# A change to a kernel

A Trainium2 kernel in raw Bass. Each change is traced through the code before it is run; then its result is given, and at the end why.

## The inputs

From the reference program:

~~~python
D_MODEL = 1024
BATCH = 1
SEQ = 512
DEPTH = 1
DEC_BATCH = 8
DEC_SEQ = 1
PAST_LEN = 4096
PAGE_SIZE = 128
CHUNK_A = 128
A_WIDTH = D_MODEL
A_HEADS = 8
A_HEAD_DIM = A_WIDTH // A_HEADS
B_HEADS = 4
B_KEY_DIM = D_MODEL // 2
B_VAL_DIM = D_MODEL
B_HK = B_KEY_DIM // B_HEADS
B_HV = B_VAL_DIM // B_HEADS
GATE_RANK = 16
GATE_NORMALIZER = 16.0
CHUNK_B = 64
N_MEM = 256
C_HEADS = 4
C_WIDTH = D_MODEL
C_HD = C_WIDTH // C_HEADS
N_BRANCH = 3
EPS = 1e-6
IN_SIZES = (A_WIDTH, A_WIDTH, A_WIDTH, B_KEY_DIM, B_KEY_DIM, B_VAL_DIM, GATE_RANK,
            B_VAL_DIM, C_WIDTH, C_WIDTH, N_BRANCH * D_MODEL)
IN_COLS = sum(IN_SIZES)
kernel_name = "gated_parallel_gmlp_gla_memxattn_step"
_drawn_inputs = setup_inputs
def setup_inputs(seed: int = 0) -> dict:
    key = jax.random.key(seed)
    ks = jax.random.split(key, 24)
    f32 = jnp.float32
    nrm = lambda k, shape, sc: jax.random.normal(k, shape, f32) * sc
    return {
        "x_prompt": nrm(ks[0], (BATCH, SEQ, D_MODEL), 1.0),
        "x_sample": nrm(ks[1], (DEC_BATCH, DEC_SEQ, D_MODEL), 1.0),
        "state_gla": nrm(ks[2], (DEPTH, DEC_BATCH, B_HEADS, B_HK, B_HV), 0.5),
        "cache_mem_k": nrm(ks[3], (DEPTH, DEC_BATCH, N_MEM, C_HEADS, C_HD), 1.0),
        "cache_mem_v": nrm(ks[4], (DEPTH, DEC_BATCH, N_MEM, C_HEADS, C_HD), 1.0),
        "mem_prompt": nrm(ks[5], (BATCH, N_MEM, D_MODEL), 1.0),
        "g_norm": 1.0 + nrm(ks[6], (DEPTH, D_MODEL), 0.05),
        "w_in": nrm(ks[7], (DEPTH, D_MODEL, IN_COLS), D_MODEL ** -0.5),
        "b_gate": nrm(ks[8], (DEPTH, N_BRANCH * D_MODEL), 0.1),
        "w_s": nrm(ks[9], (DEPTH, A_HEADS, CHUNK_A, CHUNK_A), CHUNK_A ** -0.5),
        "b_s": 1.0 + nrm(ks[10], (DEPTH, A_HEADS, CHUNK_A), 0.1),
        "ln_v_g": 1.0 + nrm(ks[11], (DEPTH, A_WIDTH), 0.05),
        "ln_v_b": nrm(ks[12], (DEPTH, A_WIDTH), 0.05),
        "w_g_up": nrm(ks[13], (DEPTH, GATE_RANK, B_KEY_DIM), GATE_RANK ** -0.5),
        "b_g": nrm(ks[14], (DEPTH, B_KEY_DIM), 0.1),
        "gn_g": 1.0 + nrm(ks[15], (DEPTH, B_HV), 0.05),
        "g_mem": 1.0 + nrm(ks[16], (DEPTH, D_MODEL), 0.05),
        "w_mem_kv": nrm(ks[17], (DEPTH, D_MODEL, 2 * C_WIDTH), D_MODEL ** -0.5),
        "w_branch": nrm(ks[18], (DEPTH, N_BRANCH, A_WIDTH, D_MODEL), A_WIDTH ** -0.5),
        "w_out": nrm(ks[19], (DEPTH, D_MODEL, D_MODEL), D_MODEL ** -0.5),
        "g_final": 1.0 + nrm(ks[20], (D_MODEL,), 0.05),
    }
def setup_inputs(seed=0):
    import zlib
    import numpy as np
    out = dict(_drawn_inputs(seed))
    spreads = {}
    factors = {'b_gate': 3.911, 'b_s': 2.957, 'gn_g': 4.042, 'cache_mem_k': 3.839, 'cache_mem_v': 3.033}
    for name, (base, spread) in spreads.items():
        noise = np.random.default_rng([zlib.crc32(name.encode()), seed]).standard_normal(out[name].shape)
        drawn = base * np.exp(spread * noise) if base else spread * noise
        out[name] = __import__('jax').numpy.asarray(drawn.astype(out[name].dtype))
    for name, factor in factors.items():
        out[name] = (out[name] * factor).astype(out[name].dtype)
    return out
~~~

## The kernel

This version passes the check below. Parts that the changes do not touch are left out, as marked.

~~~python
from contextlib import ExitStack
import concourse.bass as bass
from concourse import mybir
ALU = mybir.AluOpType
ACT = mybir.ActivationFunctionType
F32 = mybir.dt.float32
F32R = mybir.dt.float32r
AX_X = mybir.AxisListType.X
P = 128
D = 1024
KT = D // P
T = 512
NT = T // P
B = 8
TT = T + B
HALF = TT // 2
MEM = 256
MT = MEM // P
BH, BK, BV = 4, 128, 256
CH = 4
CD = 256
AH = 8
RANK = 16
SUB = 64
EPS = 1e-6
Q_SCALE = BK ** -0.5
C_SCALE = CD ** -0.5
# ... lines 28 to 38 left out
NAMES = ["K", "V", "QK", "BV", "BZ", "CQ", "GB", "AZ", "PB", "AV", "AU", "GA", "PA", "CZ", "GC", "PC", "OUT"]
BLK = {n: i for i, n in enumerate(NAMES)}
# ... lines 41 to 47 stand in the diff
    if isinstance(value, int) and value <= 0:
        return
# ... lines 50 to 52 left out
        for it in range(2):
# ... lines 54 to 57 left out
def bass_gated_parallel_step(nc, x_prompt, x_sample, state_gla, cache_mem_k, cache_mem_v,
# ... lines 59 to 65 left out
    scr_q = nc.dram_tensor("scr_q", [B, D], F32, kind="Internal").ap()
# ... lines 67 to 75 left out
    with ExitStack() as ctx:
        def sb(name, shape, dt=F32):
            return ctx.enter_context(nc.sbuf_tensor(name, shape, dt))
# ... lines 79 to 89 left out
        def sem(name):
            if name not in sems:
                sems[name] = ctx.enter_context(nc.semaphore(name))
            return sems[name]
        h_hi = sb("h_hi", [P, KT, TT], F32R)
        h_lo = sb("h_lo", [P, KT, TT], F32R)
        x_hi = sb("x_hi", [P, KT, TT], F32R)
        x_lo = sb("x_lo", [P, KT, TT], F32R)
        gate = sb("gate", [P, KT, TT])
        mz = sb("mz", [P, KT, TT])
# ... lines 100 to 104 left out
        (att, (tok,)) = overlay(
            [("k_hi", [P, 2, MEM], F32R), ("k_lo", [P, 2, MEM], F32R),
             ("v_hi", [P, MT, CD], F32R), ("v_lo", [P, MT, CD], F32R),
             ("pT_hi", [P, MT, T], F32R), ("pT_lo", [P, MT, T], F32R)],
            [("tok", [P, NT, D], F32)])
        k_hi, k_lo, v_hi, v_lo, pT_hi, pT_lo = att
        ((gd_hi, gd_lo, gd_raw), (work,)) = overlay(
            [("gd_hi", [P, KT, P], F32R), ("gd_lo", [P, KT, P], F32R), ("gd_raw", [P, KT, P], F32)],
            [("work", [P, 3840], F32)])
        state = sb("state", [P, BH, BV])
        stok = sb("stok", [B, D])
        ident = sb("ident", [P, P])
# ... lines 117 to 120 left out
        gnc = sb("gnc", [P, 2])
# ... lines 122 to 125 left out
        ocs = sb("ocs", [P, KT, B])
        w00 = sb("w00", [P, AH])
        ssq, rstd = small[:, 0:8], small[:, 8:16]
        cols = small[:, 16:24].rearrange("p (h c) -> p h c", c=2)
        e_last = small[:, 24:28]
        mx, nmx, den, rden = small[:, 28:32], small[:, 32:36], small[:, 36:40], small[:, 40:44]
# ... lines 132 to 136 left out
        dstat = small[:, 64:70]
        eps_col = small[:, 70:71]
        def piece(base, at, shape):
            n = 1
            for s in shape:
                n *= s
            v = base[:, at:at + n]
            if len(shape) == 2:
                v = v.rearrange("p (a b) -> p a b", b=shape[1])
            if len(shape) == 3:
                v = v.rearrange("p (a b c) -> p a b c", b=shape[1], c=shape[2])
            return v
        eb = piece(work, 0, (BH, P))
        enb = piece(work, 512, (BH, P))
        eB = piece(work, 1024, (BH, P))
        eBl = piece(work, 1536, (BH, P))
        e5 = piece(work, 2048, (BH, SUB))
# ... lines 154 to 156 left out
        on = piece(work, 0, (D,))
        tok_flat = tok[:, :, :].rearrange("p n d -> p (n d)")
        s_in = piece(tok_flat, 0, (2, BH, BV))
        v_bc = piece(tok_flat, 2048, (2, D))
# ... lines 161 to 167 stand in the diff
        lnb = piece(work, D, (D,))
        bs_bc = piece(work, 2 * D, (AH, P))
        mtmp = piece(work, 3 * D, (TT,))
        wsT = state[:, :, :].rearrange("p h v -> p (h v)").rearrange("p (h t) -> p h t", t=P)
        gate_flat = gate[:, :, :].rearrange("p k t -> p (k t)")
# ... lines 173 to 176 left out
        gdT = gate[0:RANK + 1, 7, :]
        mem_in = piece(gate_flat, 0, (MT, D))
# ... lines 179 to 193 stand in the diff
        prob = piece(work, 2048, (NT, MEM))
        gf_bc = piece(work, 0, (D,))
        junk2 = piece(work, D, (D,))
        mm = ctx.enter_context(nc.psum_tensor("mm", [P, 2, 2, 512], F32))
        p45 = ctx.enter_context(nc.psum_tensor("p45", [P, 2, 512], F32))
        p67 = ctx.enter_context(nc.psum_tensor("p67", [P, 2, 512], F32))
        p45_8 = p45[:, :, :].rearrange("p a (b c) -> p (a b) c", c=P)
        p67_8 = p67[:, :, :].rearrange("p a (b c) -> p (a b) c", c=P)
        p45_4 = p45[:, :, :].rearrange("p a (b c) -> p (a b) c", c=256)
        p67_4 = p67[:, :, :].rearrange("p a (b c) -> p (a b) c", c=256)
# ... lines 204 to 209 left out
        tr_used = sem("tr_used")
        stage_used = sem("stage_used")
        spilled = {n: [sem(f"{n}_spilled0"), sem(f"{n}_spilled1")] for n in ("K", "CQ")}
        block = ctx.enter_context(nc.Block())
        @block.sync
        def _(sp):
# ... lines 216 to 218 left out
            for name in NAMES:
                def body(it, g):
                    for s in range(2):
# ... lines 222 to 224 left out
                        src = source[name][:, bass.ds(it * 512 + 256 * s, 256)]
# ... lines 226 to 233 left out
        def _(pool):
            steps = [0]
            def link(*instructions):
                for ins in instructions:
                    ins.then_inc(sem("pool_link"), 1)
                steps[0] += len(instructions)
                pool.wait_ge(sem("pool_link"), steps[0])
# ... lines 241 to 247 left out
            link(*[pool.affine_select(out=tri[:, a, :], in_=tri[:, a, :], compare_op=ALU.is_ge, fill=0.0, base=0,
                                      pattern=[[1, P]], channel_multiplier=-1) for a in range(2)])
# ... lines 250 to 273 left out
            for b in range(B):
# ... lines 275 to 280 left out
                if b >= 1:
                    pool.wait_ge(sem("ss_ready"), BH * b)
                    pool.dma_start(st_sample[0, b - 1].rearrange("h k v -> k h v"), s_in[:, 1 - s]).then_inc(sem(f"ss_stored{1 - s}"), 16)
            pool.wait_ge(sem("ss_ready"), BH * B)
            pool.dma_start(st_sample[0, B - 1].rearrange("h k v -> k h v"), s_in[:, 1]).then_inc(sem("ss_stored1"), 16)
            pool.wait_ge(sem("state_ready"), NT)
            pool.dma_start(st_prompt[0, 0].rearrange("h k v -> k h v"), state[:, :, :]).then_inc(sem("st_stored"), 16)
            pool.wait_ge(sem("dq_ready"), 1)
# ... lines 289 to 298 stand in the diff
                pool.wait_ge(sem("ln_norm"), n + 1)
                link(pool.tensor_tensor(tok[:, n, :], tok[:, n, :], lng, ALU.mult))
# ... lines 301 to 326 stand in the diff
            pool.wait_ge(sem("kv_stored"), 32)
            for h in range(CH):
# ... lines 329 to 353 left out
        def _(act):
            A = nc.scalar.activation
            steps = [0]
            def link(*instructions):
                for ins in instructions:
                    ins.then_inc(sem("act_link"), 1)
                steps[0] += len(instructions)
                act.wait_ge(sem("act_link"), steps[0])
# ... lines 362 to 367 left out
            def square(rows, out, col):
                n = rows.shape[0]
                return A(out, rows, ACT.Square, accum_out=ssq[0:n, col:col + 1])
# ... lines 371 to 433 left out
            def hooks(name, c):
                if name == "K":
# ... lines 436 to 440 left out
                    elif c == 5:
                        act.wait_ge(sem("xsT_full"), 1)
                        A(h_hi[:, :, T:TT], hs[:, :, :], ACT.Copy).then_inc(sem("xT_hi"), 1)
                q = KT * (BLK[name] - BLK["BZ"]) + c
# ... lines 445 to 479 stand in the diff
                act.wait_ge(sem("z_done"), n + 1)
                link(A(gl, p67[:, 0, :], ACT.Abs))
                link(A(gl, gl, ACT.Exp, scale=-1.0))
                A(gl, gl, ACT.Ln, bias=1.0).then_inc(sem("zln"), 1)
# ... lines 484 to 496 stand in the diff
                if n >= 1:
                    gla_out_hi(n - 1)
                act.wait_ge(sem("o_done"), n + 1)
                for h in range(BH):
                    link(square(p67_4[:, h, :], on[:, h * BV:(h + 1) * BV], h))
                A(rstd[:, 0:BH], ssq[:, 0:BH], ACT.Sqrt, scale=1.0 / BV, bias=eps_col[:, :]).then_inc(sem("o_rt"), 1)
                act.wait_ge(sem("o_rs"), n + 1)
                for h in range(BH):
                    ins = A(on[:, h * BV:(h + 1) * BV], p67_4[:, h, :], ACT.Copy, scale=rden[:, h:h + 1])
                ins.then_inc(sem("on_ready"), 1)
# ... lines 507 to 509 left out
            def sample_gates():
# ... lines 511 to 513 left out
                A(zs, zs, ACT.Ln, bias=1.0).then_inc(sem("szln"), 1)
                act.wait_ge(sem("szg"), 1)
# ... lines 516 to 530 stand in the diff
                A(lstd[0:rows, :], mv[0:rows, 1:2], ACT.Sqrt, bias=eps_col[0:rows, :]).then_inc(sem("ln_rt"), 1)
            def decode_exp():
                act.wait_ge(sem("dmx"), 1)
                A(p32, p67[0:B * CH, 0, 0:MEM], ACT.Exp, scale=C_SCALE, bias=dstat[0:B * CH, 1:2],
# ... lines 535 to 540 stand in the diff
                A(x_hi[:, 2 * h:2 * h + 2, 0:T], q_raw, ACT.Copy).then_inc(sem("ap_hi"), 1)
                act.wait_ge(sem("att_loaded"), 48 * (h + 1))
                A(k_hi[:, :, :], k_raw, ACT.Copy).then_inc(sem("ap_hi"), 1)
                act.wait_ge(sem("att_loaded"), 48 * (h + 1))
# ... lines 545 to 550 stand in the diff
            def att_p(h):
                act.wait_ge(sem("apT_done"), h + 1)
                A(pT_hi[:, :, :], p67[:, :, :], ACT.Copy).then_inc(sem("apT_hi"), 1)
# ... lines 554 to 556 left out
            for name in NAMES:
# ... lines 558 to 574 left out
                if name == "PB":
                    for s in range(2):
                        act.wait_ge(spilled["CQ"][s], 16 * KT // 2)
                if name == "AV":
                    act.wait_ge(stage_used, ST["PB"] + KT)
                if name == "AU":
# ... lines 581 to 586 stand in the diff
                if name == "GC":
                    act.wait_ge(stage_used, ST["PA"] + KT)
                if name == "OUT":
                    act.wait_ge(stage_used, ST["PC"] + KT)
                def body(it, g):
# ... lines 592 to 597 stand in the diff
                            act.wait_ge(sem("merged"), c + (KT + 1))
                            A(h_hi[:, bass.ds(c, 1), :], mz[:, bass.ds(c, 1), :], ACT.Copy).then_inc(sem("m_hi"), 1)
# ... lines 600 to 610 left out
        def _(pe):
            MM, TRP = nc.tensor.matmul, nc.tensor.transpose
# ... lines 613 to 642 left out
            def hooks(name, c):
# ... lines 644 to 658 left out
                if 4 <= q <= 20:
                    n, step = divmod(q - 4, 4)
# ... lines 661 to 671 left out
                if name == "GB" and c == 4:
# ... lines 673 to 692 stand in the diff
                        ins = TRP(p45_8[:, h, :], ws_raw[:, h, :], ident[:, :])
# ... lines 694 to 708 stand in the diff
                        ins.then_inc(sem("apT_done"), 1)
                    if step == 2:
                        att_pv(h)
            def gla_z(n):
# ... lines 713 to 718 left out
                MM(p67[:, 0, :], gdT[:, n * P:(n + 1) * P], w_up, start=True, stop=True).then_inc(sem("z_done"), 1)
            def gla_cum(n):
                pe.wait_ge(sem("gl_ready"), n + 1)
                pe.wait_ge(sem("tri_ready"), 1)
                for h in range(BH):
# ... lines 724 to 735 stand in the diff
            def gla_out(n):
# ... lines 737 to 748 left out
            def gla_turn(n):
                pe.wait_ge(sem("on_ready"), n + 1)
                pe.wait_ge(sem("state_ready"), n + 1)
                for v in range(KT):
                    ins = TRP(p45_8[:, v, :], on[:, v * P:(v + 1) * P], ident[:, :])
                ins.then_inc(sem("onT_done"), 1)
# ... lines 755 to 762 stand in the diff
                    pe.wait_ge(sem("vn_ready"), NT)
                    pe.wait_ge(sem("vns_ready"), 1)
                    pe.wait_ge(sem("wsT_ready"), 1)
                if h >= 2:
                    pe.wait_ge(sem("mix_ready"), h - 1)
# ... lines 768 to 805 stand in the diff
                    for d in range(2):
                        q = [p[:, 2 * h + d, n * P:(n + 1) * P] for p in (x_hi, x_lo)]
# ... lines 808 to 854 left out
        def _(dve):
            V = nc.vector
            steps = [0]
            def link(ins):
                steps[0] += 1
                ins.then_inc(sem("dve_link"), 1)
                dve.wait_ge(sem("dve_link"), steps[0])
# ... lines 862 to 882 left out
                        V.tensor_copy(stok[:, cs], p67[0:B, j % 2, 0:P]).then_inc(sem("stok_in"), 1)
# ... lines 884 to 901 left out
            def hooks(name, c):
# ... lines 903 to 922 left out
                if 4 <= q <= 20:
                    n, step = divmod(q - 4, 4)
# ... lines 925 to 938 left out
                        gla_state(n)
# ... lines 940 to 978 stand in the diff
                    if step == 2:
                        dve.wait_ge(sem("apv_done"), h + 1)
                        dve.wait_ge(evac_done, first("CZ") + 2 * h + 2)
                        tc = t1[:, 2 * h:2 * h + 2, 0:T]
                        V.tensor_tensor(tc, p45[:, :, :], tc, ALU.mult).then_inc(sem("oc_full"), 1)
# ... lines 984 to 990 stand in the diff
                        V.tensor_tensor(x_lo[:, :, T:TT], t1[:, :, T:TT], f32(x_hi[:, :, T:TT]), ALU.subtract).then_inc(sem("oc_lo"), 1)
            def gla_gates(n):
                dve.wait_ge(sem("zln"), n + 1)
                V.scalar_tensor_tensor(out=gl, in0=p67[:, 0, :], scalar=0.0, in1=gl, op0=ALU.min,
                                       op1=ALU.subtract).then_inc(sem("gl_ready"), 1)
# ... lines 996 to 1008 stand in the diff
                link(V.scalar_tensor_tensor(out=ssb, in0=p45[:, 1, :].rearrange("p (h c) -> p h c", c=P), scalar=1.0 / TRI,
                                            in1=tri[:, 0:1, :].broadcast_to([P, BH, P]), op0=ALU.mult, op1=ALU.mult))
                V.tensor_copy(ssb[0:SUB, :, SUB:P], p67[0:SUB, 0, :].rearrange("p (h c) -> p h c", c=P)[:, :, SUB:P]).then_inc(sem("ssb_ready"), 1)
# ... lines 1012 to 1042 left out
            def sample_state(b):
                s = b % 2
                dve.wait_ge(sem(f"ss_loaded{s}"), 32 * (b // 2 + 1))
                if b == 0:
                    dve.wait_ge(sem("egs_ready"), 1)
                    dve.wait_ge(sem("sqk_taken"), 1)
                else:
                    dve.wait_ge(sem("ss_ready"), BH * b)
                for h in range(BH):
                    V.tensor_scalar(tmp_kv[:, h, :], v_bc[:, s, h * BV:(h + 1) * BV], ksT[:, h, b:b + 1], None, ALU.mult).then_inc(sem("tmp_kv"), 1)
                for h in range(BH):
                    dve.wait_ge(sem("tmp_kv"), BH * b + h + 1)
                    V.scalar_tensor_tensor(out=s_in[:, s, h, :], in0=s_in[:, s, h, :], scalar=egs[:, h, b:b + 1],
                                           in1=tmp_kv[:, h, :], op0=ALU.mult, op1=ALU.add).then_inc(sem("ss_ready"), 1)
            def layer_norm(n):
                rows, r = (tok[:, n, :], P) if n < NT else (stok[:, :], B)
                if n == 0:
                    dve.wait_ge(tr_used, TR["AV"] + KT)
                    dve.wait_ge(sem("stok_in"), 2 * KT)
                for a in range(2):
                    link(V.bn_stats(stats[0:r, a, :], rows[:, a * 512:(a + 1) * 512]))
                V.bn_aggr(mv[0:r, :], stats[0:r, :, :]).then_inc(sem("ln_mv"), 1)
                dve.wait_ge(sem("ln_rt"), n + 1)
                link(V.reciprocal(lrst[0:r, :], lstd[0:r, :]))
                V.tensor_scalar(rows, rows, mv[0:r, 0:1], lrst[0:r, :], ALU.subtract, ALU.mult).then_inc(sem("ln_norm"), 1)
                if n == NT:
                    dve.wait_ge(sem("ln_norm"), NT + 1)
                    dve.wait_ge(sem("a_loaded"), 48)
                    link(V.tensor_tensor(rows, rows, lng[0:B, :], ALU.mult))
                    V.tensor_tensor(rows, rows, lnb[0:B, :], ALU.add).then_inc(sem("vns_ready"), 1)
            def mix(h):
# ... lines 1074 to 1078 left out
                                bs_bc[:, h:h + 1, :].broadcast_to([P, NT, P]), ALU.add)
                link(V.tensor_scalar(mtmp[:, T:TT], p67[:, h % 2, 0:B], w00[:, h:h + 1], bs_bc[:, h, 0:1], ALU.mult, ALU.add))
# ... lines 1081 to 1116 stand in the diff
                    dve.wait_ge(sem("ap_hi"), 3 * h + n + 1)
                    V.tensor_tensor(dst, src, f32(top), ALU.subtract).then_inc(sem("ap_lo"), 1)
# ... lines 1119 to 1193 left out
~~~

## The check

Each version is built for the chip and then run in the instruction-level simulator with its race detector on. The run must end, and the outputs must be finite and agree with the reference within bounds. A version can fail by a data race, a semaphore race, a deadlock, NaN or inf, wrong values, a read of memory that it has not written, or a refusal by the build. The simulator fills memory that was never written with NaN and refuses most reads of bytes that still belong to an earlier tile. The race detector takes semaphore waits and drains, with what follows from them, as order. Queue order serves between TensorE's matmuls and transposes, except in the row-tile case below; on another engine it does not order a compute instruction's write after an earlier compute instruction's read, whatever the distance. It also counts as data races, when nothing orders them, two engines on one PSUM bank and 32-partition quadrant, reads included; two matmuls from different row tiles of one tiling mode into one bank and quadrant; and two Pool instructions in which different Q7 cores both read or both write the same 16 partitions, the cores being counted from each operand's start partition. A wait on an engine's compute instruction covers its earlier compute instructions. Most reads of SBUF or PSUM bytes last written under another tensor's name are refused, padding included.

## Change 1, to the kernel above

~~~diff
--- before.py
+++ after.py
@@ -41,7 +41,7 @@
 NTILES = KT * len(NAMES)
 TR = {n: KT * i for i, n in enumerate(["K", "V", "BV", "AV", "OUT"])}
 ST = {n: KT * i for i, n in enumerate(["PB", "AU", "PA", "PC"])}
-IRREGULAR = {"K", "BZ", "CQ", "GB", "AZ", "PB", "AU", "GA", "PA", "CZ", "GC", "OUT"}
+IRREGULAR = {"K", "BZ", "CQ", "GB", "AZ", "PB", "AV", "AU", "GA", "PA", "CZ", "GC", "OUT"}
 def first(name):
     return KT * BLK[name]
 def wait(eng, sem, value):
@@ -161,7 +161,7 @@
         egs = piece(work, 0, (BH, B))
         zs = piece(work, 32, (BH, B))
         qmask = piece(work, 64, (BH, B, B))
-        ons = piece(work, 512, (D,))
+        ons = piece(work, 512, (BV,))
         tmp_kv = piece(work, 1536, (BH, BV))
         zmn = piece(work, 2560, (BH, B))
         lng = piece(work, 0, (D,))
@@ -179,15 +179,14 @@
         xs_in = mz_flat[0:B, 0:D]
         junk = mz_flat[:, D:2 * D]
         x_in = piece(t1_flat, 0, (NT, D))
-        kc = tok[:, 0:2, :]
-        vc = tok[:, 2:4, :]
-        q_bc = piece(work, 0, (2, D))
-        sc = piece(work, 2048, (MT, B * CH))
-        p32 = work[0:B * CH, 2112:2368]
-        pdT = piece(work, 2368, (MT, B * CH))
-        pmask = piece(work, 2432, (MT, B, B * CH))
-        o_sb = work[0:B * CH, 0:D]
-        sel = work[0:B * CH, 2944:2976].rearrange("p (h b) -> p h b", b=B)
+        kc = piece(gate_flat, 0, (2, D))
+        q_bc = piece(gate_flat, 2 * D, (2, D))
+        p32 = gate_flat[0:B * CH, 2 * D:2 * D + MEM]
+        pz = piece(work, 3592, (MT, B, 2 * CH))
+        sc = piece(work, 3744, (MT, B * CH))
+        sel = piece(work, 3808, (CH, 2, 4))
+        o_sb = piece(work, 2 * D, (D,))
+        v_slots = [work[:, 0:D], work[:, D:2 * D]] + [tok[:, (i - 2) % 4, :] for i in range(2, B * MT)]
         q_raw = piece(work, 0, (2, T))
         k_raw = piece(work, 1024, (2, MEM))
         v_raw = piece(work, 1536, (MT, CD))
@@ -289,10 +288,22 @@
             pool.dma_start(scr_q, work[0:B, 2048:2048 + D]).then_inc(sem("dq_stored"), 16)
             pool.wait_ge(sem("dq_stored"), 16)
             pool.wait_ge(sem("obs_ready"), 1)
+            pool.memset(pz.rearrange("p m b c -> p (m b c)"), 0.0).then_inc(sem("sel_ready"), 1)
+            link(pool.memset(sel.rearrange("p h g j -> p (h g j)"), 0.0))
+            pool.affine_select(out=sel, in_=sel, compare_op=ALU.not_equal, fill=1.0, base=0,
+                               pattern=[[-1, CH], [-4, 2], [-32, 4]], channel_multiplier=1).then_inc(sem("sel_ready"), 1)
             pool.dma_start(lng, ln_v_g[0:1, :].broadcast_to([P, D])).then_inc(sem("a_loaded"), 16)
             pool.dma_start(lnb, ln_v_b[0:1, :].broadcast_to([P, D])).then_inc(sem("a_loaded"), 16)
             pool.dma_start(bs_bc.rearrange("p h t -> p (h t)"), b_s.rearrange("l h t -> l (h t)").broadcast_to([P, D])).then_inc(sem("a_loaded"), 16)
             pool.wait_ge(stage_used, ST["PB"] + KT)
+            for i in range(B * MT):
+                if i >= 2:
+                    pool.wait_ge(sem("dsc_done"), CH * (i - 1))
+                if i % 2 == 0:
+                    pool.dma_start(q_bc[:, i // 2 % 2], scr_q[i // 2:i // 2 + 1, :].broadcast_to([P, D])).then_inc(sem(f"qb_loaded{i // 2 % 2}"), 16)
+                src = cache_mem_k[0, i // 2].rearrange("(n p) h d -> p n (h d)", p=P)[:, i % 2, :]
+                pool.dma_start(kc[:, i % 2], src).then_inc(sem(f"kc_loaded{i % 2}"), 16)
+            pool.wait_ge(sem("dsc_done"), CH * B * MT)
             pool.dma_start(ws_raw, w_s[0].rearrange("h t s -> t h s")).then_inc(sem("ws_loaded"), 16)
             pool.wait_ge(sem("a_loaded"), 48)
             for n in range(NT):
@@ -301,26 +312,21 @@
                 pool.tensor_tensor(tok[:, n, :], tok[:, n, :], lnb, ALU.add).then_inc(sem("vn_ready"), 1)
             pool.wait_ge(sem("vns_ready"), 1)
             pool.dma_start(vn_sample.rearrange("l b t h c -> (l b t) (h c)"), stok[:, :]).then_inc(sem("vns_stored"), 16)
+            def load_v(i):
+                g, m, j = i // 8, i // 4 % 2, i % 4
+                src = cache_mem_v[0, 4 * g + j].rearrange("(n p) h d -> p n (h d)", p=P)[:, m, :]
+                slot = "w" if i < 2 else str((i - 2) % 4)
+                pool.dma_start(v_slots[i], src).then_inc(sem("vc_loaded" + slot), 16)
+            pool.wait_ge(sem("vn_ready"), NT)
+            pool.wait_ge(sem("vns_ready"), 1)
+            load_v(0)
+            load_v(1)
             pool.wait_ge(sem("mix_done"), AH)
+            for i in range(2, B * MT):
+                if i >= 6:
+                    pool.wait_ge(sem("dpv_done"), i - 3)
+                load_v(i)
             pool.wait_ge(sem("mix_lo"), AH)
-            link(pool.memset(pmask.rearrange("p a b c -> p (a b c)"), 0.0), pool.memset(sel.rearrange("p h b -> p (h b)"), 0.0))
-            pool.affine_select(out=sel, in_=sel, compare_op=ALU.not_equal, fill=1.0, base=0,
-                               pattern=[[-1, CH], [-CH, B]], channel_multiplier=1).then_inc(sem("sel_ready"), 1)
-            def load_v(i):
-                if i >= 2:
-                    pool.wait_ge(sem("dpv_done"), i - 1)
-                src = cache_mem_v[0, i // 2].rearrange("(n p) h d -> p n (h d)", p=P)[:, i % 2, :]
-                pool.dma_start(vc[:, i % 2], src).then_inc(sem(f"vc_loaded{i % 2}"), 16)
-            for i in range(B * MT):
-                if i >= 2:
-                    pool.wait_ge(sem("dsc_done"), CH * (i - 1))
-                if i % 2 == 0:
-                    pool.dma_start(q_bc[:, i // 2 % 2], scr_q[i // 2:i // 2 + 1, :].broadcast_to([P, D])).then_inc(sem(f"qb_loaded{i // 2 % 2}"), 16)
-                src = cache_mem_k[0, i // 2].rearrange("(n p) h d -> p n (h d)", p=P)[:, i % 2, :]
-                pool.dma_start(kc[:, i % 2], src).then_inc(sem(f"kc_loaded{i % 2}"), 16)
-            for i in range(B * MT):
-                load_v(i)
-            pool.wait_ge(sem("ocs_ready"), 1)
             for n in range(2):
                 pool.wait_ge(spilled["K"][n], 16 * KT // 2)
                 pool.wait_ge(spilled["CQ"][n], 16 * KT // 2)
@@ -445,35 +451,45 @@
                 if 4 <= q <= 20:
                     n, step = divmod(q - 4, 4)
                     if step == 0:
-                        gla_norm(n - 1)
                         gla_gate(n)
                     if step == 1 and n < NT:
                         gla_exps(n)
                 if name == "GB" and c == 4:
                     gla_out_hi(NT - 1)
                     sample_gates()
-                if name == "AZ" and c == KT - 1:
-                    sample_norm()
-                if name == "AU" and c < NT + 1:
-                    ln_root(c)
+                if name == "AZ" and c == 5:
+                    act.wait_ge(sem("obs_full"), 2)
+                    A(x_hi[:, :, T:TT], mz[:, :, T:TT], ACT.Copy).then_inc(sem("obs_hi"), 1)
+                if name == "AU" and c == 2:
+                    decode_exp()
+                if name == "AU" and 2 <= c <= NT + 2:
+                    ln_root(c - 2)
                 if name == "GA":
                     act.wait_ge(sem("mix_ready"), c + 1)
                     A(x_hi[:, c, :], t1[:, c, :], ACT.Copy).then_inc(sem("mix_hi"), 1)
-                if name == "PA" and c == 4:
-                    decode_exp()
-                u = KT * (BLK[name] - BLK["CZ"]) + c - 1
+                u = KT * (BLK[name] - BLK["CZ"]) + c
                 if 0 <= u < 16:
                     h, step = divmod(u, 4)
                     if step == 0:
-                        att_hi(h)
                         att_exp(h)
+                    if step == 3 and h < CH - 1:
+                        att_hi(h + 1)
                     if step == 1:
                         att_p(h)
                     if step == 2:
                         att_out(h)
-                    if u == KT - 2:
+                    if u == KT - 1:
                         act.wait_ge(sem("ocz_ready"), 1)
                         A(x_hi[:, :, T:TT], t1[:, :, T:TT], ACT.Copy).then_inc(sem("oc_hi"), 1)
+            def before_evac(name, c):
+                q = KT * (BLK[name] - BLK["BZ"]) + c
+                if 8 <= q <= 20 and q % 4 == 0:
+                    gla_norm(q // 4 - 2)
+                if name == "AZ" and c == 5:
+                    sample_norm()
+                u = KT * (BLK[name] - BLK["CZ"]) + c
+                if u == 0:
+                    att_hi(0)
             def gla_gate(n):
                 if n >= NT:
                     return
@@ -484,13 +500,16 @@
             def gla_exps(n):
                 act.wait_ge(sem("cum_done"), n + 1)
                 link(A(cols, p67_4[:, :, 63:256:192], ACT.Copy))
-                A(eb, p67_4[:, :, 0:P], ACT.Exp)
-                A(enb, p67_4[:, :, 0:P], ACT.Exp, scale=-1.0)
-                A(eB, p67_4[:, :, P:256], ACT.Exp)
+                A(eb, p67_4[:, :, 0:P], ACT.Exp).then_inc(sem("exps"), 1)
+                A(enb, p67_4[:, :, 0:P], ACT.Exp, scale=-1.0).then_inc(sem("exps"), 1)
                 for h in range(BH):
-                    A(eBl[:, h, :], p67_4[:, h, P:256], ACT.Exp, scale=-1.0, bias=cols[:, h, 1:2])
-                    A(e5[:, h, :], p67_4[:, h, 0:SUB], ACT.Exp, scale=-1.0, bias=cols[:, h, 0:1])
-                A(e_last, cols[:, :, 1], ACT.Exp).then_inc(sem("exps"), 1)
+                    ins = A(eBl[:, h, :], p67_4[:, h, P:256], ACT.Exp, scale=-1.0, bias=cols[:, h, 1:2])
+                ins.then_inc(sem("exps"), 1)
+                for h in range(BH):
+                    ins = A(e5[:, h, :], p67_4[:, h, 0:SUB], ACT.Exp, scale=-1.0, bias=cols[:, h, 0:1])
+                ins.then_inc(sem("exps"), 1)
+                A(e_last, cols[:, :, 1], ACT.Exp)
+                A(eB, p67_4[:, :, P:256], ACT.Exp).then_inc(sem("exps"), 1)
             def gla_norm(n):
                 if n < 0:
                     return
@@ -516,15 +535,10 @@
                 A(egs, egs, ACT.Exp, scale=TRI).then_inc(sem("egs_ready"), 1)
             def sample_norm():
                 act.wait_ge(sem("so_done"), B)
-                for h in range(BH):
-                    link(square(p67_4[0:B, h, :], ons[0:B, h * BV:(h + 1) * BV], h))
-                A(rstd[0:B, 0:BH], ssq[0:B, 0:BH], ACT.Sqrt, scale=1.0 / BV, bias=eps_col[0:B, :]).then_inc(sem("so_rt"), 1)
+                link(square(p67[:, 0, 0:BV], ons, 0))
+                A(rstd[:, 0:1], ssq[:, 0:1], ACT.Sqrt, scale=1.0 / BV, bias=eps_col[:, :]).then_inc(sem("so_rt"), 1)
                 act.wait_ge(sem("so_rs"), 1)
-                for h in range(BH):
-                    ins = A(ons[0:B, h * BV:(h + 1) * BV], p67_4[0:B, h, :], ACT.Copy, scale=rden[0:B, h:h + 1])
-                ins.then_inc(sem("ons_ready"), 1)
-                act.wait_ge(sem("obs_full"), 2)
-                A(x_hi[:, :, T:TT], mz[:, :, T:TT], ACT.Copy).then_inc(sem("obs_hi"), 1)
+                A(ons, p67[:, 0, 0:BV], ACT.Copy, scale=rden[:, 0:1]).then_inc(sem("ons_ready"), 1)
             def ln_root(n):
                 rows = P if n < NT else B
                 act.wait_ge(sem("ln_mv"), n + 1)
@@ -535,6 +549,8 @@
                   accum_out=dstat[0:B * CH, 2:3]).then_inc(sem("dexp"), 1)
             def att_hi(h):
                 act.wait_ge(prod_done, first("PA") + KT)
+                if h == 0:
+                    act.wait_ge(sem("dpv_done"), B * MT)
                 if h >= 1:
                     act.wait_ge(sem("apv_done"), h)
                 act.wait_ge(sem("att_loaded"), 48 * (h + 1))
@@ -545,6 +561,8 @@
                 A(v_hi[:, :, :], v_raw, ACT.Copy).then_inc(sem("ap_hi"), 1)
             def att_exp(h):
                 act.wait_ge(sem("anmx"), h + 1)
+                if h == 0:
+                    act.wait_ge(sem("docs_done"), 1)
                 for n in range(NT):
                     A(prob[:, n, :], p45_4[:, n, :], ACT.Exp, scale=C_SCALE, bias=nmx[:, n:n + 1],
                       accum_out=den[:, n:n + 1]).then_inc(sem("aexp"), 1)
@@ -581,6 +599,7 @@
                     act.wait_ge(tr_done, TR["AV"] + KT)
                 if name == "GA":
                     act.wait_ge(sem("wsT_ready"), 1)
+                    act.wait_ge(sem("dpT_done"), 1)
                 if name == "CZ":
                     act.wait_ge(sem("mix_lo"), AH)
                     act.wait_ge(sem("mix_hi"), AH)
@@ -592,6 +611,8 @@
                     for j in range(4):
                         nj = (j + 2) % 4
                         hi(g + j + 2, nj, (it + 2 * BLK[name] + (1 if j < 2 else 2)) * 16)
+                        if name in IRREGULAR:
+                            before_evac(name, 4 * it + j)
                         evac(name, it, j, g)
                         if name == "PC":
                             c = it * 4 + j
@@ -673,20 +694,22 @@
                     for h in range(BH):
                         ins = MM(p67[:, 0, h * B:(h + 1) * B], w_up[:, h * P:(h + 1) * P], gdT[:, T:TT], start=(h == 0), stop=(h == BH - 1), skip_group_check=True)
                     ins.then_inc(sem("sz_done"), 1)
-                if name == "AZ":
-                    sample_out(c)
-                if name == "AZ" and c == KT - 1:
+                if name == "GB" and c >= 5:
+                    sample_out(c - 5)
+                if name == "AZ" and c <= 4:
+                    sample_out(c + 3)
+                if name == "AZ" and c == 5:
                     pe.wait_ge(sem("ons_ready"), 1)
                     pe.wait_ge(sem("ob_full"), 2 * NT)
-                    for v in range(KT):
-                        ins = TRP(p45_8[:, v, 0:B], ons[0:B, v * P:(v + 1) * P], ident[0:B, 0:B])
+                    for a in range(2):
+                        ins = TRP(p45[:, 0, a * P:(a + 1) * P], ons[:, a * P:(a + 1) * P], ident[:, :])
                     ins.then_inc(sem("onsT_done"), 1)
                 if name == "PB" and c == 0:
                     pe.wait_ge(sem("qs_ready"), KT)
                     for k in range(KT):
                         ins = TRP(p67_8[0:B, k, :], qsT[:, k, :], ident[:, :])
                     ins.then_inc(sem("dq_T"), 1)
-                if name == "AU" and c == 0:
+                if name == "AU" and c == 6:
                     pe.wait_ge(sem("ws_loaded"), 16)
                     pe.wait_ge(tr_used, TR["AV"] + KT)
                     for h in range(AH):
@@ -694,15 +717,17 @@
                     ins.then_inc(sem("wsT_done"), 1)
                 if name == "GA":
                     mix(c)
-                if name == "PA":
-                    decode(c)
-                u = KT * (BLK[name] - BLK["CZ"]) + c - 1
+                if name in ("AU", "PA", "CZ"):
+                    decode(name, c)
+                u = KT * (BLK[name] - BLK["CZ"]) + c
                 if 0 <= u < 16:
                     h, step = divmod(u, 4)
                     if step == 0:
                         att_scores(h)
                     if step == 1:
                         pe.wait_ge(sem("ap_ready"), NT * (h + 1))
+                        if h == 0:
+                            pe.wait_ge(sem("ocs_ready"), 1)
                         for m in range(MT):
                             for n in range(NT):
                                 ins = TRP(p67[:, m, n * P:(n + 1) * P], prob[:, n, m * P:(m + 1) * P], ident[:, :])
@@ -724,12 +749,13 @@
                     ins = MM(p67_4[:, h, :], gl[:, h * P:(h + 1) * P], tri[:, :, :], start=True, stop=True)
                 ins.then_inc(sem("cum_done"), 1)
             def gla_scores(n):
-                pe.wait_ge(sem("ops_ready"), n + 1)
+                pe.wait_ge(sem("ops_ready"), 2 * n + 1)
                 if n >= 1:
                     pe.wait_ge(sem("ob_full"), 2 * n)
                 for h in range(BH):
                     TRP(p45[:, 0, h * P:(h + 1) * P], eBl[:, h, :], ident[:, :])
                     MM(p45[:, 1, h * P:(h + 1) * P], enb[:, h, :], eb[:, h, :], start=True, stop=True)
+                pe.wait_ge(sem("ops_ready"), 2 * n + 2)
                 for h in range(BH):
                     ins = MM(p67[0:SUB, 0, h * P:(h + 1) * P], e5[:, h, :], eb[:, h, :], start=True, stop=True)
                 ins.then_inc(sem("sc_done"), 1)
@@ -755,8 +781,8 @@
             def sample_out(b):
                 pe.wait_ge(sem("ss_ready"), BH * (b + 1))
                 for h in range(BH):
-                    ins = MM(p67_4[0:B, h, :], qmask[:, h, b, :], s_in[:, b % 2, h, :],
-                             start=(b == 0 and h % 2 == 0), stop=(b == B - 1), skip_group_check=True)
+                    ins = MM(p67[32 * h:32 * h + B, 0, 0:BV], qmask[:, h, b, :], s_in[:, b % 2, h, :],
+                             start=(b == 0), stop=(b == B - 1), skip_group_check=True)
                 ins.then_inc(sem("so_done"), 1)
             def mix(h):
                 if h == 0:
@@ -768,38 +794,45 @@
                 for n in range(NT):
                     MM(p45[:, h % 2, n * P:(n + 1) * P], tok[:, n, h * P:(h + 1) * P], wsT[:, h, :], start=True, stop=True)
                 TRP(p67[:, h % 2, 0:B], stok[:, h * P:(h + 1) * P], ident[0:B, 0:B]).then_inc(sem("mix_done"), 1)
-            def decode(c):
-                if c == 4:
+            def decode(name, c):
+                if name == "AU" and c == 2:
                     pe.wait_ge(sem("dsc_done"), B * MT * CH)
-                    pe.wait_ge(sem("mix_ready"), AH)
+                    pe.wait_ge(tr_used, TR["AV"] + KT)
+                    pe.wait_ge(sem("stok_in"), 2 * KT)
                     for m in range(MT):
                         ins = TRP(p67[0:B * CH, 0, m * P:(m + 1) * P], sc[:, m, :], ident[:, :])
                     ins.then_inc(sem("dsT_done"), 1)
-                if c == 5:
+                if name == "AU" and c == 3:
                     pe.wait_ge(sem("dp_ready"), 1)
                     for m in range(MT):
                         ins = TRP(p67[:, 1, m * B * CH:(m + 1) * B * CH], p32[:, m * P:(m + 1) * P], ident[0:B * CH, 0:B * CH])
                     ins.then_inc(sem("dpT_done"), 1)
-                if c >= 6:
-                    for i in range(8 * (c - 6), 8 * (c - 5)):
-                        b, m = divmod(i, MT)
-                        pe.wait_ge(sem("pm_ready"), b + 1)
-                        pe.wait_ge(sem(f"vc_loaded{i % 2}"), 16 * (i // 2 + 1))
-                        for a in range(2):
-                            ins = MM(p45[0:B * CH, a, :], pmask[:, m, b, :], vc[:, i % 2, a * 512:(a + 1) * 512],
-                                     start=(i == 0), stop=(i == B * MT - 1))
-                        ins.then_inc(sem("dpv_done"), 1)
-                if c == 7:
+                if name == "PA" and c % 2 == 1:
+                    r = c // 2
+                    g, m = divmod(r, 2)
+                    if r == 0:
+                        pe.wait_ge(sem("mix_ready"), AH)
+                        pe.wait_ge(sem("pm_ready"), 2)
+                    for a in range(2):
+                        for j in range(4):
+                            i = 4 * r + j
+                            if a == 0 and i < 2:
+                                pe.wait_ge(sem("vc_loadedw"), 32)
+                            elif a == 0:
+                                pe.wait_ge(sem(f"vc_loaded{(i - 2) % 4}"), 16 * ((i - 2) // 4 + 1))
+                            ins = MM(p45[32 * j:32 * j + 8, a, :], pz[:, m, 4 * g + j, :], v_slots[i][:, a * 512:(a + 1) * 512],
+                                     start=(r == 0), stop=(r == 3), skip_group_check=True)
+                            if a == 1:
+                                ins.then_inc(sem("dpv_done"), 1)
+                if name == "CZ" and c == 0:
                     pe.wait_ge(sem("do_ready"), 1)
-                    pe.wait_ge(sem("sel_ready"), 1)
+                    pe.wait_ge(sem("sel_ready"), 2)
                     for k in range(KT):
-                        ins = MM(p67[:, 0, k * B:(k + 1) * B], o_sb[:, k * P:(k + 1) * P], sel[:, k // 2, :],
+                        ins = MM(p67[:, 0, k * B:(k + 1) * B], o_sb[:, k * P:(k + 1) * P], sel[:, k // 2, :, :],
                                  start=(k == 0), stop=(k == KT - 1), skip_group_check=True)
                     ins.then_inc(sem("docs_done"), 1)
             def att_scores(h):
                 pe.wait_ge(sem("ap_lo"), 3 * (h + 1))
-                if h == 0:
-                    pe.wait_ge(sem("ocs_ready"), 1)
                 if h >= 1:
                     pe.wait_ge(sem("oc_full"), h)
                 for n in range(NT):
@@ -940,39 +973,62 @@
                 if name == "GB" and c == 4:
                     gla_out_lo(NT - 1)
                     sample_prepare()
-                if name == "AZ":
-                    sample_state(c)
-                if name == "AZ" and c == KT - 1:
+                if name == "GB" and c >= 5:
+                    sample_state(c - 5)
+                if name == "AZ" and c <= 4:
+                    sample_state(c + 3)
+                if name == "AZ" and c == 5:
                     dve.wait_ge(sem("so_rt"), 1)
-                    V.reciprocal(rden[0:B, 0:BH], rstd[0:B, 0:BH]).then_inc(sem("so_rs"), 1)
+                    V.reciprocal(rden[:, 0:1], rstd[:, 0:1]).then_inc(sem("so_rs"), 1)
                     dve.wait_ge(sem("onsT_done"), 1)
                     for a in range(2):
                         m = mz[:, a:KT:2, T:TT]
-                        V.scalar_tensor_tensor(out=m, in0=p45_8[:, a:KT:2, 0:B], scalar=gnc[:, a:a + 1], in1=m,
+                        o = p45[:, 0, a * P:(a + 1) * P].rearrange("p (h c) -> p h c", c=32)[:, :, 0:B]
+                        V.scalar_tensor_tensor(out=m, in0=o, scalar=gnc[:, a:a + 1], in1=m,
                                                op0=ALU.mult, op1=ALU.mult).then_inc(sem("obs_full"), 1)
                     dve.wait_ge(sem("obs_hi"), 1)
                     V.tensor_tensor(x_lo[:, :, T:TT], mz[:, :, T:TT], f32(x_hi[:, :, T:TT]), ALU.subtract).then_inc(sem("obs_ready"), 1)
                 if name == "PB" and c == 1:
                     dve.wait_ge(sem("dq_T"), 1)
                     V.tensor_copy(work[0:B, 2048:2048 + D].rearrange("p (a b) -> p a b", a=2), p67[0:B, :, :]).then_inc(sem("dq_ready"), 1)
+                if name == "AV" and c >= 1:
+                    decode_scores(range(max(0, 2 * c - 3), 2 * c - 1))
                 if name == "AU":
-                    if c == 0:
+                    if c == 6:
                         dve.wait_ge(sem("wsT_done"), 1)
                         dve.wait_ge(sem("st_stored"), 16)
                         V.scalar_tensor_tensor(out=wsT, in0=p45_8, scalar=1.0 / TRI, in1=tri[:, 1:2, :].broadcast_to([P, AH, P]),
                                                op0=ALU.mult, op1=ALU.mult).then_inc(sem("wsT_ready"), 1)
-                    if c <= NT:
-                        layer_norm(c)
+                    if c == 0:
+                        decode_scores((13, 14))
+                    if c == 1:
+                        decode_scores((15,))
+                    if c == 2:
+                        decode_softmax()
+                    if c == 3:
+                        dve.wait_ge(sem("dpT_done"), 1)
+                        dve.wait_ge(sem("sel_ready"), 1)
+                        pT = p67[:, 1, 0:MT * B * CH].rearrange("p (m b h) -> p m b h", b=B, h=CH)
+                        for g in range(2):
+                            V.tensor_copy(pz[:, :, 4 * g:4 * g + 4, 4 * g:4 * g + 4], pT[:, :, 4 * g:4 * g + 4, :]).then_inc(sem("pm_ready"), 1)
+                    if 2 <= c <= NT + 2:
+                        layer_norm(c - 2)
                 if name == "GA":
                     mix(c)
-                if name == "PA":
-                    decode(c)
-                u = KT * (BLK[name] - BLK["CZ"]) + c - 1
+                if name == "PA" and c == 7:
+                    dve.wait_ge(sem("dpv_done"), B * MT)
+                    V.tensor_copy(o_sb.rearrange("p (a b) -> p a b", a=2), p45[:, :, :]).then_inc(sem("do_ready"), 1)
+                if name == "CZ" and c == 0:
+                    att_lo(0)
+                    dve.wait_ge(sem("docs_done"), 1)
+                    V.tensor_copy(ocs[:, :, :], p67[:, 0, 0:KT * B].rearrange("p (k b) -> p k b", b=B)).then_inc(sem("ocs_ready"), 1)
+                u = KT * (BLK[name] - BLK["CZ"]) + c
                 if 0 <= u < 16:
                     h, step = divmod(u, 4)
                     if step == 0:
-                        att_lo(h)
                         att_soft(h)
+                    if step == 3 and h < CH - 1:
+                        att_lo(h + 1)
                     if step == 1:
                         dve.wait_ge(sem("apT_hi"), h + 1)
                         V.tensor_tensor(pT_lo[:, :, :], p67[:, :, :], f32(pT_hi[:, :, :]), ALU.subtract).then_inc(sem("apT_lo"), 1)
@@ -984,7 +1040,7 @@
                         n_hi = h + 1 if h < 2 else h + 2
                         dve.wait_ge(sem("oc_hi"), n_hi)
                         V.tensor_tensor(x_lo[:, 2 * h:2 * h + 2, 0:T], tc, f32(x_hi[:, 2 * h:2 * h + 2, 0:T]), ALU.subtract).then_inc(sem("oc_lo"), 1)
-                    if u == KT - 2:
+                    if u == KT - 1:
                         dve.wait_ge(evac_done, first("CZ") + KT)
                         V.tensor_tensor(t1[:, :, T:TT], t1[:, :, T:TT], ocs[:, :, :], ALU.mult).then_inc(sem("ocz_ready"), 1)
                         dve.wait_ge(sem("oc_hi"), 3)
@@ -996,13 +1052,17 @@
             def gla_ops(n):
                 q = t1[:, 0:BH, n * P:(n + 1) * P]
                 k = t1[:, BH:2 * BH, n * P:(n + 1) * P]
-                dve.wait_ge(sem("exps"), n + 1)
+                dve.wait_ge(sem("exps"), 5 * n + 1)
                 dve.wait_ge(evac_done, first("QK") + KT)
                 V.scalar_tensor_tensor(out=eb, in0=q, scalar=Q_SCALE, in1=eb, op0=ALU.mult, op1=ALU.mult)
+                dve.wait_ge(sem("exps"), 5 * n + 2)
                 V.tensor_tensor(enb, k, enb, ALU.mult)
-                V.scalar_tensor_tensor(out=eB, in0=q, scalar=Q_SCALE, in1=eB, op0=ALU.mult, op1=ALU.mult)
+                dve.wait_ge(sem("exps"), 5 * n + 3)
                 V.tensor_tensor(eBl, k, eBl, ALU.mult)
+                dve.wait_ge(sem("exps"), 5 * n + 4)
                 V.tensor_tensor(e5, k[:, :, 0:SUB], e5, ALU.mult).then_inc(sem("ops_ready"), 1)
+                dve.wait_ge(sem("exps"), 5 * n + 5)
+                V.scalar_tensor_tensor(out=eB, in0=q, scalar=Q_SCALE, in1=eB, op0=ALU.mult, op1=ALU.mult).then_inc(sem("ops_ready"), 1)
             def gla_masks(n):
                 dve.wait_ge(sem("sc_done"), n + 1)
                 V.tensor_copy(ktk, p45[:, 0, :].rearrange("p (h c) -> p h c", c=P))
@@ -1081,36 +1141,24 @@
                 V.tensor_tensor(t1[:, h, :], t1[:, h, :], mtmp, ALU.mult).then_inc(sem("mix_ready"), 1)
                 dve.wait_ge(sem("mix_hi"), h + 1)
                 V.tensor_tensor(x_lo[:, h, :], t1[:, h, :], f32(x_hi[:, h, :]), ALU.subtract).then_inc(sem("mix_lo"), 1)
-            def decode(c):
-                if c < 4:
-                    for i in range(4 * c, 4 * c + 4):
-                        b, m = divmod(i, MT)
-                        dve.wait_ge(sem(f"kc_loaded{i % 2}"), 16 * (i // 2 + 1))
-                        if m == 0:
-                            dve.wait_ge(sem(f"qb_loaded{b % 2}"), 16 * (b // 2 + 1))
-                        for h in range(CH):
-                            k = kc[:, i % 2, h * CD:(h + 1) * CD]
-                            V.tensor_tensor_reduce(k, k, q_bc[:, b % 2, h * CD:(h + 1) * CD], 1.0, 0.0, ALU.mult, ALU.add,
-                                                   sc[:, m, b * CH + h:b * CH + h + 1]).then_inc(sem("dsc_done"), 1)
+            def decode_scores(tiles):
+                for i in tiles:
+                    b, m = divmod(i, MT)
+                    dve.wait_ge(sem(f"kc_loaded{i % 2}"), 16 * (i // 2 + 1))
+                    if m == 0:
+                        dve.wait_ge(sem(f"qb_loaded{b % 2}"), 16 * (b // 2 + 1))
+                    for h in range(CH):
+                        k = kc[:, i % 2, h * CD:(h + 1) * CD]
+                        V.tensor_tensor_reduce(k, k, q_bc[:, b % 2, h * CD:(h + 1) * CD], 1.0, 0.0, ALU.mult, ALU.add,
+                                               sc[:, m, b * CH + h:b * CH + h + 1]).then_inc(sem("dsc_done"), 1)
+            def decode_softmax():
                 n = B * CH
-                if c == 4:
-                    dve.wait_ge(sem("dsT_done"), 1)
-                    link(V.tensor_reduce(dstat[0:n, 0:1], p67[0:n, 0, 0:MEM], AX_X, ALU.max))
-                    V.tensor_scalar(dstat[0:n, 1:2], dstat[0:n, 0:1], -C_SCALE, None, ALU.mult).then_inc(sem("dmx"), 1)
-                    dve.wait_ge(sem("dexp"), 1)
-                    link(V.reciprocal(dstat[0:n, 3:4], dstat[0:n, 2:3]))
-                    V.tensor_scalar(p32, p32, dstat[0:n, 3:4], None, ALU.mult).then_inc(sem("dp_ready"), 1)
-                if c == 5:
-                    dve.wait_ge(sem("dpT_done"), 1)
-                    link(V.tensor_copy(pdT, p67[:, 1, 0:MT * n].rearrange("p (m a) -> p m a", a=n)))
-                    dve.wait_ge(sem("sel_ready"), 1)
-                    for b in range(B):
-                        V.tensor_copy(pmask[:, :, b, b * CH:(b + 1) * CH], pdT[:, :, b * CH:(b + 1) * CH]).then_inc(sem("pm_ready"), 1)
-                if c == 7:
-                    dve.wait_ge(sem("dpv_done"), B * MT)
-                    V.tensor_copy(o_sb.rearrange("p (a b) -> p a b", a=2), p45[0:n, :, :]).then_inc(sem("do_ready"), 1)
-                    dve.wait_ge(sem("docs_done"), 1)
-                    V.tensor_copy(ocs[:, :, :], p67[:, 0, 0:KT * B].rearrange("p (k b) -> p k b", b=B)).then_inc(sem("ocs_ready"), 1)
+                dve.wait_ge(sem("dsT_done"), 1)
+                link(V.tensor_reduce(dstat[0:n, 0:1], p67[0:n, 0, 0:MEM], AX_X, ALU.max))
+                V.tensor_scalar(dstat[0:n, 1:2], dstat[0:n, 0:1], -C_SCALE, None, ALU.mult).then_inc(sem("dmx"), 1)
+                dve.wait_ge(sem("dexp"), 1)
+                link(V.reciprocal(dstat[0:n, 3:4], dstat[0:n, 2:3]))
+                V.tensor_scalar(p32, p32, dstat[0:n, 3:4], None, ALU.mult).then_inc(sem("dp_ready"), 1)
             def att_lo(h):
                 for n, (dst, src, top) in enumerate(((x_lo[:, 2 * h:2 * h + 2, 0:T], q_raw, x_hi[:, 2 * h:2 * h + 2, 0:T]),
                                                      (k_lo[:, :, :], k_raw, k_hi[:, :, :]), (v_lo[:, :, :], v_raw, v_hi[:, :, :]))):
~~~

### Trace

1. Hunks in order.
- AV joins IRREGULAR. `ons` shrinks to BV columns. kc and q_bc move to `gate_flat`, as does p32. sc, sel and o_sb move within `work`, where pz is new, and `v_slots` spans work and tok.
- Pool: pz memset, sel select, K loads before ws_raw, V loads through six slots, `ocs_ready` wait removed.
- ACT: `before_evac`, exps counted five per n, sample_norm over 128 partitions, new waits dpv_done, docs_done and dpT_done.
- PE: sample_out from GB c=5 into column tiles of p67 bank 0, decode in AU/PA/CZ, ops_ready at two per n, attention one column earlier.
- DVE: decode_scores in AV/AU, softmax in AU, pz copies, o_sb at PA 7, ocs at CZ 0.

2. Space in `work` (3840). mtmp is 3072..3592, pz 2·8·8=128 gives 3592..3720, sc 64 gives 3744..3808, sel 32 gives 3808..3840, o_sb is 2048..3072. In gate (4160): kc 0..2048, q_bc 2048..4096, p32 2048..2304. Everything fits.

3. Exps. For n=0, ACT increments after eb(1), enb(2), eBl(3), e5(4), eB(5). DVE waits 5n+1..5n+5 in that order; n=3 ends at 20. e_last is issued before eB, so 5n+5 covers it. Can PE write p67 bank 0 while ACT still reads it for eB? The e5 matmuls sit behind `ops_ready, 2 * n + 2`, which follows DVE's eB op, which follows exps 5n+5. The first block touches only p45, with its operands covered by 2n+1. Closed.

4. gla_norm. `q // 4 - 2` gives 0,1,2,3 at q=8,12,16,20, the same n as before, in CQ and GB, both irregular. It now waits o_rs ahead of the evacuation of that column. Could DVE need that evacuation before its hook? The DVE body is left out. In printed code DVE adds an explicit `evac_done` wait inside its u==KT-1 hook, which suggests its body does not wait already. The same question applies to sample_norm at AZ 5 (so_rs). No printed line forms a cycle.

5. sample_out. b=0..2 in GB 5..7, b=3..7 in AZ 0..4; DVE sample_state matches. The output is p67[32h:32h+8, 0, 0:256], K=128, one quadrant per h. `start=(b == 0)` clears only its own bank × quadrant, as the Trainium skill's PSUM page states, so the four groups do not disturb each other. The wait on ss_ready follows egs_ready, hence ACT's reads of p67 are finished.

6. Square reads all 128 partitions of bank 0. Are partitions 8..31 of each quadrant unwritten? Earlier GLA outputs filled p67_4 on every partition and `sz` wrote columns 0..31, all under the name p67 and finite. The transpose column is 32h+b; `rearrange("p (h c)", c=32)[:, :, 0:B]` picks it, and mz slice a:KT:2 is 2h+a. The shapes are [128,4,8] on both sides. Values hold. rstd stays positive through eps.

7. K stream. AV c=1 takes tile 0, c=2 takes 1,2, c=7 takes 11,12, AU 0 takes 13,14, AU 1 takes 15. Slot i%2 is reloaded after dsc_done 4(i-1), meaning tiles up to i-2. q slot for b=2 loads at i=4 after tiles 0..2; b=0 used 0 and 1. The gate bytes are free after stage_used PB+8. ws_raw loads after dsc_done 64. Does GA overwrite p32 or ws_raw? ACT waits wsT_ready and dpT_done. Fine, with ws_raw's position left out.

8. Softmax. PE at AU 2 waits dsc_done 64 (DVE AU 1), tr_used and stok_in before p67 bank 0. ACT does decode_exp, then ln_root(0); DVE does softmax, then layer_norm(0): same order, no cycle. p32 overlays q_bc, whose reads precede dmx. dpT uses bank 1. mix(1) rewrites bank 1 after wsT_ready, a DVE increment at AU 6, later than the pz copies. mix(0) on bank 0 follows ACT's exp through dexp and dp_ready.

9. sel_ready has two Pool increments. Could the second arrive first? The affine_select is behind link on the sel memset, and a wait on a Pool compute instruction covers earlier compute instructions of Pool, so value 1 is the pz memset. DVE waits 1, PE waits 2. These bytes' earlier users are behind obs_ready.

10. V stream. load_v(0),(1) overwrite lng and lnb after vn_ready 4 and vns_ready. Tiles 2..5 use tok after mix_done 8. Tile 6 waits dpv_done 3 (tile 2 done); tile 15 waits 12 (tile 11). Increments run in j order under a==1. PE's thresholds: i=2 gives 16 on sem 0, i=6 gives 32, i=15 gives 64 on sem 1. r=1 needs tiles 4..7, available after r=0. No hang.

11. Values of PV. pz column 4g+h is nonzero for batches of group g, so row 32j+4g+h accumulates m=0,1; start at r=0 covers g=0 and g=1 rows of the quadrant. sel is 1 where p=h+4g+32j, and column 4g+j is the batch. Other rows of p45 hold finite mix results, multiplied by zero. These are column tiles with K=128, so no differing row tiles. mix_ready 8 frees p45.

12. Removed `ocs_ready` on Pool: q_raw/k_raw/v_raw at 0..2048 follow dpv_done 12, beyond tiles 0 and 1; o_sb is not there. prob overlaps o_sb, closed by `docs_done` in att_exp(0). k_hi over tok is closed by dpv_done 16. p67 for apT is closed by PE's ocs_ready wait; scores into p45 by do_ready.

13. Attention order. At u=7 ACT does att_hi(2), then the ocz copy; DVE does att_lo(2), then ocz_ready. That is the same order, and oc_hi 3 is still the sample copy. att_hi(h+1) waits apv_done h+1, issued at step 2. u=15 lands in GC 7.

14. Forecast: no printed line leaves an access open. The riskiest new access is the V tiles in work and tok under attention data, closed by `dpv_done, B * MT` and the Pool's i-3 waits. The residual risk is the hidden DVE body against before_evac, and ws_raw's place. A pass is expected.

Verdict before the run: it passes the check (chance of passing: 80 in 100).

### Result

The version passed the check.

## Why change 1 passed

A near version failed with a data race:

~~~text
RaceCondition: Single-core race (core 0)
WRITE(work) without proper synchronization with prior op READ(work) which is Pool instruction #104, but this WRITE is only synchronized with Pool instructions through #103. The current op is SDMA packets on SWDGE queue 0 (qPoolDynamic) engines 0,1,2,3,4,5,6,7,8,9,10,11,12,13,14,15 (#84 on engine 0).
Prior Instruction I-665 :  PL TensorTensor wait:S[pool_link]>=9 out=[dt.float32@tok_set+3072:[[4096, 128], [1, 1024]]] in=[dt.float32@tok_set+3072:[[4096, 128], [1, 1024]], dt.float32@work_set+1024:[[3840, 128], [1, 1024]]] op=AluOpType.add  update:S[vn_ready]++1
[cut]
~~~

From that version to this one:

~~~diff
--- before.py
+++ after.py
@@ -318,4 +318,6 @@
                 slot = "w" if i < 2 else str((i - 2) % 4)
                 pool.dma_start(v_slots[i], src).then_inc(sem("vc_loaded" + slot), 16)
+            pool.wait_ge(sem("vn_ready"), NT)
+            pool.wait_ge(sem("vns_ready"), 1)
             load_v(0)
             load_v(1)
@@ -548,4 +550,6 @@
             def att_hi(h):
                 act.wait_ge(prod_done, first("PA") + KT)
+                if h == 0:
+                    act.wait_ge(sem("dpv_done"), B * MT)
                 if h >= 1:
                     act.wait_ge(sem("apv_done"), h)
~~~

The easiest place to break was the early V prefetch. `load_v(0)` and `load_v(1)` are DMAs into `work[:, 0:D]` and `work[:, D:2 * D]`, the bytes of `lng` and `lnb`. Pool's own `tensor_tensor(tok[:, n, :], tok[:, n, :], lnb, ALU.add)` reads `lnb` up to the last n, and DVE's `n == NT` branch reads rows of both.

The line that keeps it right is `pool.wait_ge(sem("vn_ready"), NT)` ahead of the two loads. The near version lacks it. The `pool.wait_ge(sem("vns_ready"), 1)` added beside it repeats a wait that already stands before the `vn_sample` store, so DVE's reads were covered in both versions. Its message names a `WRITE(work)` by SDMA packets against Pool instruction #104, a TensorTensor add reading `work_set+1024`, which is `lnb`, with `vn_ready` as its update. The write was ordered only through #103. Issue order on Pool's queue did not help: the check takes semaphore waits and drains, with what follows from them, as order. The `vn_ready` wait covers exactly that add.

The same step also adds `act.wait_ge(sem("dpv_done"), B * MT)` in `att_hi(0)`. ACT's `k_hi`/`v_hi` writes overlay `tok`, from which PE reads V tiles. The message does not test that line. `prod_done` at PA's end is likely not proof that PE's later hook matmuls finished.

On a chip. No chip run of this version is shown, and a pass in the simulator leaves that open.

The trace in hindsight. The forecast was right. Step 10 decided it: tiles 0 and 1 overwrite `lng` and `lnb` only after vn_ready 4 and vns_ready 1. Step 12 closed the `tok` overlay with dpv_done 16.

Step 12's "q_raw/k_raw/v_raw at 0..2048 follow dpv_done 12" also holds: v_raw is piece(work, 1536, (MT, CD)), which ends at 2048, and Pool's last wait in the loop is `i - 3` at i = 15, which is 12. Tiles 0 and 1 are the first two increments. 

Steps 4, 7 and 14 rested on left-out lines: the DVE body against `before_evac`, and the place of `ws_raw`. The pass settles both for the simulator.

To carry over. When a DMA prefetch is moved into bytes that the issuing engine's own compute instructions still read, check for a semaphore wait or an explicit drain that covers the last of those reads, since issue order on that queue gives none.
